# A change to a kernel

A Trainium2 kernel in raw Bass. Each change is traced through the code before it is run; then its result is given, and at the end why.

## The inputs

From the reference program:

~~~python
D_MODEL = 1024
BATCH = 1
SEQ = 1024
DEPTH = 1
EXPAND = 2
D_INNER = EXPAND * D_MODEL
D_CONV = D_INNER // 2
D_RET = D_INNER - D_CONV
RET_HEADS = 4
RET_QK_DIM = 256
RET_V_DIM = D_RET // RET_HEADS
CONV_WIDTH = 31
CHUNK = 128
ROPE_BASE = 10000.0
NORM_EPS = 1e-6
N_IN = 3 * D_CONV + 2 * RET_HEADS * RET_QK_DIM + 2 * D_RET
_first_inputs = first_inputs
_narrow_inputs = first_inputs
CHUNK_2 = 64
D_MIX = D_MODEL
HEAD_DIM = 64
GROUP_W = D_MIX // 4
A_GROUPS = GROUP_W // HEAD_DIM
A_BLOCK = 128
B_HEADS = GROUP_W // HEAD_DIM
B_PREV_CHUNKS = 8
B_BAND = (B_PREV_CHUNKS + 1) * CHUNK_2
REL_CLIP = 128
C_HEADS = GROUP_W // HEAD_DIM
IDX_HEADS = 8
IDX_DIM = 64
TOPK_MAX = 256
Q_BLOCK = 128
T5_BUCKETS = 32
T5_MAX_DIST = 128
N_MEM = 256
M_HEADS = GROUP_W // HEAD_DIM
DEEPNORM_ALPHA = (2 * DEPTH) ** 0.25
DEEPNORM_BETA = (8 * DEPTH) ** -0.25
LN_EPS = 1e-5
D_IN = sum(SPLITS)
_first_inputs_2 = second_inputs
_narrow_inputs_2 = second_inputs
CHUNK_3 = 64
D_FF = 2816
def setup_inputs(seed=0):
    out = dict(first_inputs(seed))
    for name, value in second_inputs(seed + 1).items():
        if name != "x":
            out[name + "_2"] = value
    for name, value in third_inputs(seed + 2).items():
        if name != "x":
            out[name + "_3"] = value
    return out
def setup_inputs(seed=0):
    import zlib
    import numpy as np
    out = dict(_drawn_inputs(seed))
    spreads = {}
    factors = {}
    for name, (base, spread) in spreads.items():
        noise = np.random.default_rng([zlib.crc32(name.encode()), seed]).standard_normal(out[name].shape)
        drawn = base * np.exp(spread * noise) if base else spread * noise
        out[name] = __import__('jax').numpy.asarray(drawn.astype(out[name].dtype))
    for name, factor in factors.items():
        out[name] = (out[name] * factor).astype(out[name].dtype)
    return out
~~~

## The kernel

This version passes the check below. Parts that the changes do not touch are left out, as marked.

~~~python
from contextlib import ExitStack
import numpy as np
import concourse.bass as bass
from concourse import mybir
F32 = mybir.dt.float32
F32R = mybir.dt.float32r
I32 = mybir.dt.int32
ACT = mybir.ActivationFunctionType
ALU = mybir.AluOpType
AXX = mybir.AxisListType.X
P = 128
S = 1024
D = 1024
KT = D // P
TT = S // P
HALF = 512
# ... lines 17 to 20 left out
NEG = -1.0e30
# ... lines 22 to 44 left out
        self.eng, self.sem, self.n = eng, sem, 0
# ... lines 46 to 56 left out
def build(nc, a, out):
    top = ExitStack()
    held = []
    def sem(name):
        held.append(nc.alloc_semaphore(name))
        return held[-1]
    def clear_semaphores(keep=()):
        nc.clear_and_free_semaphores([s for s in held if not any(s is k for k in keep)])
        nc.all_engine_barrier()
        held[:] = list(keep)
    def at(kb, name, shape, dt=F32):
        size = 4 * int(np.prod(shape[1:]))
        assert kb * 1024 + size <= 206 * 1024, (name, kb, size)
        return nc.alloc_sbuf_tensor_at(name, shape, dt, offset=17 * 1024 + int(kb * 1024))
    with top:
        cols = at(0, "cols", [P, N_COLS])
        ident = at(2.5, "ident", [P, P])
# ... lines 74 to 79 left out
        pair = [top.enter_context(nc.psum_tensor(f"pair{i}", [P, 2, HALF], F32)) for i in range(4)]
# ... lines 81 to 115 left out
        with nc.Block() as block:
            @block.sync
            def _(sp):
                sp.dma_start(cols[:], a["cols"]).then_inc(consts_in, 16)
                sp.dma_start(ident[:], a["ident"]).then_inc(consts_in, 16)
# ... lines 121 to 148 left out
            def _(dve):
# ... lines 150 to 177 left out
                for k in range(KT):
# ... lines 179 to 181 left out
                    nc.vector.tensor_tensor(u_lo[:, k, :], u_raw[:, k % 2, :], u_hi[:, k, :].bitcast(F32),
                                            ALU.subtract).then_inc(u_lo_ok, 1)
# ... lines 184 to 224 left out
        def split_tiles(pool, parts, n, ready, hi_ok, split, used, base):
            w_hi, w_lo = parts
            with pool.Fori(0, n // 2) as i:
                for s in range(2):
# ... lines 229 to 234 left out
                    nc.gpsimd.tensor_tensor(w_lo[:, s, :, :], wt[:, s, :, :], w_hi[:, s, :, :].bitcast(F32),
                                            ALU.subtract).then_inc(split, 1)
# ... lines 237 to 255 left out
        def split_rows(pool, parts, n, ready, hi_ok, split, used):
            for n in range(n):
# ... lines 258 to 260 left out
                nc.gpsimd.tensor_tensor(half_slot(parts[0], s), half_slot(wt, s),
                                        ones_col[:].broadcast_to([P, HALF]), ALU.mult).then_inc(hi_ok, 1)
                pool.wait_ge(hi_ok, n + 1)
                nc.gpsimd.tensor_tensor(half_slot(parts[1], s), half_slot(wt, s), half_slot(parts[0], s).bitcast(F32),
                                        ALU.subtract).then_inc(split, 1)
# ... lines 266 to 452 left out
        def first_vector(dve):
# ... lines 454 to 477 left out
            def center():
                dve.wait_ge(mu_mm, 1)
                for k in range(KT):
                    nc.vector.tensor_tensor(cT[:, k, :], cT[:, k, :], flat(pair[2]), ALU.subtract).then_inc(cent_ok, 1)
# ... lines 482 to 495 left out
            def rotate(i):
# ... lines 497 to 507 left out
                nc.vector.tensor_tensor(x1, x1, rot2[:], ALU.subtract).then_inc(rot_step, 1)
                dve.wait_ge(rot_step, i * 6 + 4)
                nc.vector.tensor_tensor(x2, x2, rot1[:], ALU.add).then_inc(rot_step, 1)
            def low_part(n):
                dve.wait_ge(job_hi, n + 1)
                nc.vector.tensor_tensor(slot_view(w_parts[1], n), slot_view(wt, n),
                                        slot_view(w_parts[0], n).bitcast(F32), ALU.subtract).then_inc(job_lo, 1)
# ... lines 515 to 733 left out
        def ret_vector(dve):
            chain = Count(dve, ret_dve)
            def mask(c):
# ... lines 737 to 741 left out
            def point_low(j):
                dve.wait_ge(pw_hi, j + 1)
                nc.vector.tensor_tensor(whole(pw_parts[1], j % 2), whole(wt, j % 2),
                                        whole(pw_parts[0], j % 2).bitcast(F32), ALU.subtract).then_inc(pw_lo, 1)
            dve.wait_ge(ret_in, 32)
            mask(0)
            chain.then(nc.vector.memset(state[:], 0.0))
            for c in range(TT):
# ... lines 750 to 770 left out
                for h in range(HEADS):
                    o = pair[2][:, h // 2, h % 2 * RET_DK:(h % 2 + 1) * RET_DK]
                    nc.vector.tensor_scalar(onorm[:, h, :], o, mv[:, h, 0:1], rs[:, 2, h:h + 1], ALU.subtract,
                                            ALU.mult).then_inc(on_ok, 1)
                if c + 1 < TT:
                    mask(c + 1)
                if 1 <= c <= 4:
                    for k in (2 * c - 2, 2 * c - 1):
                        dve.wait_ge(c_hi_ok, k + 1)
                        nc.vector.tensor_tensor(c_lo[:, k, :], cT[:, k, :], c_hi[:, k, :].bitcast(F32),
                                                ALU.subtract).then_inc(c_lo_ok, 1)
# ... lines 782 to 799 left out
        def project_out(tag, lhs, w_tile, w_order, w_loads, res_src, xt, tmp, small, g_bc, b_bc, g_src, b_src, dst,
# ... lines 801 to 816 left out
            with nc.Block() as block:
                @block.sync
                def _(sp):
# ... lines 820 to 825 left out
                    for t in range(TT):
# ... lines 827 to 829 left out
                        if t + ring < TT:
                            if hT is not None:
# ... lines 832 to 835 left out
                def _(pe):
                    def transposes(t):
# ... lines 838 to 840 left out
                        for k in range(KT):
                            last = nc.tensor.transpose(pair[2][:, k // 4, k % 4 * P:(k % 4 + 1) * P],
                                                       xt[:, t % ring, k * P:(k + 1) * P], ident[:])
                        last.then_inc(tr_mm, 1)
                    def product(n, k, t, h):
                        bank = pair[t % 2][:, h, :]
                        if split:
                            return products(bank, [x[:, k, t * P:(t + 1) * P] for x in split["x"]],
                                            [w[:, k, h * HALF:(h + 1) * HALF] for w in split["w"]], n, nk)
                        return nc.tensor.matmul(bank, lhs(k, t), w_tile(k)[:, h * HALF:(h + 1) * HALF],
# ... lines 851 to 865 left out
                    for t in range(2, TT):
# ... lines 867 to 871 left out
                        if hT is not None:
# ... lines 873 to 875 left out
                    if hT is not None:
# ... lines 877 to 882 left out
                def _(act):
# ... lines 884 to 894 left out
                    for t in range(TT):
# ... lines 896 to 902 left out
                        if t and hT is not None:
                            evacuate(act, t - 1)
                    if hT is not None:
                        evacuate(act, TT - 1)
                @block.vector
                def _(dve):
                    chain = Count(dve, own)
                    if split:
                        for n, k in enumerate(w_order):
                            dve.wait_ge(part_hi, 2 * n + 1)
                            nc.vector.tensor_tensor(split["w"][1][:, k, :], w_tile(k),
                                                    split["w"][0][:, k, :].bitcast(F32), ALU.subtract).then_inc(part_lo, 1)
                            dve.wait_ge(part_hi, 2 * n + 2)
                            nc.vector.tensor_tensor(split["x"][1][:, k, :], split["raw"][:, k, :],
                                                    split["x"][0][:, k, :].bitcast(F32), ALU.subtract).then_inc(part_lo, 1)
                    dve.wait_ge(vec_in, 16 * len(vecs))
                    def low_part(t):
                        dve.wait_ge(tr_ok, t + 1)
                        nc.vector.tensor_tensor(hT[1][:, :, t * P:(t + 1) * P],
                                                flat(pair[2]).rearrange("p (k s) -> p k s", s=P),
                                                hT[0][:, :, t * P:(t + 1) * P].bitcast(F32),
                                                ALU.subtract).then_inc(lo_ok, 1)
                    for t in range(TT):
# ... lines 926 to 942 left out
                        for h in range(2):
                            chain.mark(nc.vector.bn_stats(st[:, 6 * h:6 * h + 6], x_[:, h * HALF:(h + 1) * HALF]))
# ... lines 945 to 947 left out
                        chain.then(nc.vector.scalar_tensor_tensor(x_, x_, mv_[:, 0:1], g_bc[:], ALU.subtract, ALU.mult))
# ... lines 949 to 969 left out
        ch_hi, ch_lo, ch_mm, ch_out, h2_lo_ok = (sem(x) for x in ("ch_hi", "ch_lo", "ch_mm", "ch_out", "h2_lo_ok"))
# ... lines 971 to 978 left out
        NK = 2 * KT
# ... lines 980 to 989 left out
        def out_lows(dve, upto):
            for n in range(at_low[0], min(upto, N_STEPS)):
                k = K_ORDER[n % NK]
                dve.wait_ge(wo_hi_ok, n + 1)
                nc.vector.tensor_tensor(wo_parts[1][:, n % 2, :], wo_raw[:, n % 2, :],
                                        wo_parts[0][:, n % 2, :].bitcast(F32), ALU.subtract).then_inc(wo_lo_ok, 1)
                if n < NK:
                    x = x_parts(k)
                    dve.wait_ge(x_hi_ok, n + 1)
                    nc.vector.tensor_tensor(x[1][:, k % KT, :], (ycT if k < KT else yrT)[:, k % KT, :],
                                            x[0][:, k % KT, :].bitcast(F32), ALU.subtract).then_inc(x_lo_ok, 1)
# ... lines 1001 to 1044 left out
        def out_tensor(pe):
            def transposes(t):
# ... lines 1047 to 1049 left out
                for k in range(KT):
                    last = nc.tensor.transpose(pair[1][:, k // 4, k % 4 * P:(k % 4 + 1) * P],
                                               xo[t % 3][:, k * P:(k + 1) * P], ident[:])
                last.then_inc(tr_mm, 1)
            for n in range(N_STEPS):
# ... lines 1055 to 1061 left out
                for j, t in enumerate(O_GROUPS[g]):
# ... lines 1063 to 1068 left out
                    for h in range(2):
                        last = products(bank_of[j][:, h, :],
                                        [x[:, k % KT, t * P:(t + 1) * P] for x in x_parts(k)],
                                        [w[:, n % 2, h * HALF:(h + 1) * HALF] for w in wo_parts], i, NK)
# ... lines 1073 to 1090 left out
        def out_scalar(act):
# ... lines 1092 to 1112 left out
            for g, tokens in enumerate(O_GROUPS):
                at0 = NK * (g + 1)
                highs(at0 + 2)
# ... lines 1116 to 1118 left out
                for j, t in enumerate(tokens):
# ... lines 1120 to 1124 left out
                    if j == 1:
                        highs(at0 + 3)
                act.wait_ge(sq_done, tokens[-1] + 1)
                nc.scalar.activation(sd1, ssq, ACT.Sqrt, bias=eps6[:], scale=1.0 / D).then_inc(rms_ok, 1)
                highs(at0 + 6)
# ... lines 1130 to 1133 left out
                for j, t in enumerate(tokens):
                    highs(at0 + 12 + j)
# ... lines 1136 to 1139 left out
        def out_vector(dve):
# ... lines 1141 to 1148 left out
            def normalize(j, t):
# ... lines 1150 to 1152 left out
                for h in range(2):
                    nc.vector.bn_stats(st1[:, j, 6 * h:6 * h + 6], xo[j][:, h * HALF:(h + 1) * HALF]).then_inc(bn_ok, 1)
                dve.wait_ge(bn_ok, 2 * (t + 1))
                nc.vector.bn_aggr(mv1[:, j, :], st1[:, j, :]).then_inc(bnv_ok, 1)
            def center(j, t):
                dve.wait_ge(bnv_ok, t + 1)
                nc.vector.scalar_tensor_tensor(xo[j][:], xo[j][:], mv1[:, j, 0:1], lg_bc[:], ALU.subtract,
# ... lines 1160 to 1164 left out
            def low_part(t):
                dve.wait_ge(tr_ok, t + 1)
                nc.vector.tensor_tensor(h2_parts[1][:, :, t * P:(t + 1) * P],
                                        flat(pair[1]).rearrange("p (k s) -> p k s", s=P),
                                        h2_parts[0][:, :, t * P:(t + 1) * P].bitcast(F32),
                                        ALU.subtract).then_inc(h2_lo_ok, 1)
# ... lines 1171 to 1173 left out
            for g, tokens in enumerate(O_GROUPS):
                at0 = NK * (g + 1)
# ... lines 1176 to 1179 left out
                out_lows(dve, at0 + 1)
                add(0, tokens[0])
                out_lows(dve, at0 + 2)
                for j, t in enumerate(tokens[1:]):
                    add(j + 1, t)
                out_lows(dve, at0 + 3)
# ... lines 1186 to 1190 left out
                for j, t in enumerate(tokens):
                    normalize(j, t)
                    out_lows(dve, at0 + 4 + j)
                for j, t in enumerate(tokens):
                    center(j, t)
                    if j == 1:
                        out_lows(dve, at0 + 7)
# ... lines 1198 to 1200 left out
                for j, t in enumerate(tokens):
                    finish(j, t)
                    out_lows(dve, at0 + 8 + j)
# ... lines 1204 to 1228 left out
        def row_buffers(n):
            width = N_R2 - NR0 if n else NR0
            return (at(116 + KT * width / 256, f"row_hi{n}", [P, KT, width], F32R),
# ... lines 1232 to 1237 stand in the diff
        ch_part_hi = [at(kb, f"ch_hi{i}", [P, KT, P], F32R) for i, kb in enumerate((177, 104, 108, 176.5, 180.5))]
        mem_in, kv_mm, kv_ok, memT_mm, memT_ok = (sem("mem_in"), sem("kv_mm"), sem("kv_ok"), sem("memT_mm"),
                                                  sem("memT_ok"))
# ... lines 1241 to 1243 left out
        corner_set, counts_ok, step_ok, cand_ok, thr_ok, tie_step = (sem("top_" + x) for x in (
# ... lines 1245 to 1247 left out
        logits = [(t, g) for t in range(2, TT) for g in range(8)]
        groups = [("iq", 4, ACT.Identity, 0.125), ("ik", 1, ACT.Identity, 1.0), ("cg", 2, ACT.Silu, 1.0),
                  ("a_u", 2, ACT.Gelu_apprx_tanh, 1.0), ("a_g", 2, ACT.Silu, 1.0), ("bq", 2, ACT.Identity, 0.125),
# ... lines 1251 to 1256 stand in the diff
        mixedT = at(52, "mixedT", [P, KT, S])
        wsT = at(136, "wsT", [P, HEADS, P])
        a_row = at(138, "a_row", [1, HEADS * P])
# ... lines 1260 to 1278 left out
        def channel_step(pe, n, i):
            h, k = divmod(i, KT)
            if i == 0:
                pe.wait_ge(ch_lo, n + 1)
                used = [m for m in range(n) if CH_PAIR[m] == CH_PAIR[n]]
                if used:
                    pe.wait_ge(ch_out, used[-1] + 1)
            last = products(pair[CH_PAIR[n]][:, h, :], [ch_hi_of(n)[:, k, :], ch_part_lo[n % 3][:, k, :]],
                            [x[:, k, h * HALF:(h + 1) * HALF] for x in h2_parts], k, KT)
# ... lines 1288 to 1292 left out
        def mix_sync(sp):
# ... lines 1294 to 1299 left out
            sp.wait_ge(relu_ok, len(logits))
            sp.wait_ge(acc_ok, len(logits))
# ... lines 1302 to 1309 left out
            for n in range(10, N_CH):
                channel_weights(sp, n)
        def mix_gpsimd(pool):
            for n in range(N_CH):
                pool.wait_ge(ch_hi, n + 1)
                nc.gpsimd.tensor_tensor(ch_part_lo[n % 3][:], ch_raw[n % 3], ch_hi_of(n)[:].bitcast(F32),
                                        ALU.subtract).then_inc(ch_lo, 1)
            pool.wait_ge(ch_mm, N_CH)
# ... lines 1318 to 1325 left out
        def mix_tensor(pe):
            def row_projection(step, n):
                c0, c1 = row_columns(n)
                pe.wait_ge(row_lo, step + 1)
                pe.wait_ge(b_in, 16)
                for t in range(TT):
# ... lines 1332 to 1334 left out
                    bank = row_bank(j)[:, 0:c1 - c0]
# ... lines 1336 to 1338 left out
                    nc.tensor.matmul(bank, ones_row[:], b_row[:, c0:c1], start=False, stop=True).then_inc(row_mm, 1)
            for n in (3, 4):
                for h in range(2):
                    channel(pe, n, h)
            pe.wait_ge(ch_out, 3)
            row_projection(0, 1)
# ... lines 1345 to 1350 stand in the diff
                    pe.wait_ge(relu_ok, n - 1)
                for c0 in range(0, (t + 1) * P, HALF):
                    w = min(HALF, (t + 1) * P - c0)
                    for r in (0, 64):
                        last = nc.tensor.matmul(pair[(n + r // 64) % 3][:, c0 // HALF, 0:w],
                                                chT[chan("iq", g // 2)][r:r + 64, t * P:(t + 1) * P],
# ... lines 1357 to 1363 stand in the diff
            pe.wait_ge(ch_out, 7)
            row_projection(1, 0)
            pe.wait_ge(mem_in, 48)
            for m in range(2):
                for k in range(KT):
                    last = nc.tensor.transpose(pair[1 + m][:, k // 4, k % 4 * P:(k % 4 + 1) * P],
                                               mem_sb[:, m, k * P:(k + 1) * P], ident[:])
# ... lines 1371 to 1389 left out
            pe.wait_ge(ch_out, 18)
# ... lines 1391 to 1405 left out
            for n in range(SGU_AT, N_CH):
# ... lines 1407 to 1410 left out
        def mix_scalar(act):
# ... lines 1412 to 1414 left out
            def evacuate(n):
                o, func, scale = channels[n]
                act.wait_ge(ch_mm, n + 1)
                nc.scalar.activation(chT[o][:], flat(pair[CH_PAIR[n]]), func, bias=col("b_in_2", o),
                                     scale=scale).then_inc(ch_out, 1)
            def row_evacuation(step, n):
                c0, c1 = row_columns(n)
                for t in range(TT):
                    j = step * TT + t
                    act.wait_ge(row_mm, j + 1)
                    nc.scalar.activation(row2[:, t, c0:c1], row_bank(j)[:, 0:c1 - c0], ACT.Copy).then_inc(row_ok, 1)
# ... lines 1426 to 1439 left out
            for n, (t, g) in enumerate(logits):
                act.wait_ge(lg_mm, n + 1)
                if n >= 2:
                    act.wait_ge(acc_ok, n - 1)
                w = (t + 1) * P
# ... lines 1445 to 1451 stand in the diff
            act.wait_ge(ch_mm, 7)
            channel_high(act, 8)
            evacuate(6)
            row_evacuation(1, 0)
# ... lines 1456 to 1465 left out
            for n in range(7, N_CH):
                act.wait_ge(ch_mm, n + 1)
                if n + 2 < N_CH:
# ... lines 1469 to 1474 left out
            for n in range(LATE, N_CH):
                evacuate(n)
        def mix_vector(dve):
            chain = Count(dve, a_own)
            def row_low(step, n):
                dve.wait_ge(row_hi, step + 1)
                nc.vector.tensor_tensor(w_row[n][2][:], w_row[n][1][:], w_row[n][0][:].bitcast(F32),
                                        ALU.subtract).then_inc(row_lo, 1)
            def gate_statistics():
# ... lines 1484 to 1493 left out
                for t in range(TT):
                    chain.mark(nc.vector.scalar_tensor_tensor(row2[:, t, 0:MEM], row2[:, t, 0:MEM], mva[:, t, 0:1],
                                                              a_g_bc[:], ALU.subtract, ALU.mult))
# ... lines 1497 to 1503 left out
            def gate_product(c):
                dve.wait_ge(a_mm, c + 1)
                dve.wait_ge(ch_out, 9)
                u = chT[chan("a_u", c)][:]
                nc.vector.tensor_tensor(u, flat(pair[c]), u, ALU.mult).then_inc(a_mul, 1)
            def scores(t):
                return choice[:, SC_AT[t]:SC_AT[t] + (t + 1) * P]
            def count(n, t, least, op):
                w, at0 = (t + 1) * P, 6 * n + t - 2
                if at0 >= 2:
                    dve.wait_ge(counts_ok, at0 - 1)
                nc.vector.tensor_scalar(counted[:, t % 2, 0:w], scores(t), least, None, op, ALU.add,
                                        accum_out=found[:, t - 2:t - 1]).then_inc(counts_ok, 1)
# ... lines 1517 to 1522 stand in the diff
                                    ALU.mult).then_inc(iws_ok, 1)
            dve.wait_ge(iws_ok, 1)
            for n, (t, g) in enumerate(logits):
                w = (t + 1) * P
                sc = scores(t)
                dve.wait_ge(relu_ok, n + 1)
                if g == 0:
                    nc.vector.tensor_scalar(sc, relu[:, n % 2, 0:w], iws[:, t, g:g + 1], None,
                                            ALU.mult).then_inc(acc_ok, 1)
                else:
                    dve.wait_ge(acc_ok, n)
                    nc.vector.scalar_tensor_tensor(sc, relu[:, n % 2, 0:w], iws[:, t, g:g + 1], sc, ALU.mult,
# ... lines 1535 to 1537 left out
            dve.wait_ge(acc_ok, len(logits))
            for t in range(2, TT):
                last = nc.vector.memset(choice[0:64, SC_AT[t] + t * P + 64:SC_AT[t] + (t + 1) * P], 0.98 * LOWEST)
# ... lines 1541 to 1547 left out
            nc.vector.tensor_scalar(thr, found, TOPK - 0.5, 1.0, ALU.is_ge, ALU.subtract).then_inc(thr_ok, 1)
# ... lines 1549 to 1567 left out
                if n in (26, 28):
                    gate_product((n - 26) // 2)
            dve.wait_ge(thr_ok, 32)
            for t in range(2, TT):
# ... lines 1572 to 1577 stand in the diff
            least, room = top_i[:, 0, t - 2:t - 1].bitcast(F32), top_f[:, 1, t - 2:t - 1]
            dve.wait_ge(tie_step, n + 1)
            if i == 0:
                nc.vector.tensor_scalar(x, sc, least, None, ALU.is_equal).then_inc(tie_step, 1)
            elif i == 1:
                nc.vector.tensor_tensor_scan(out=x, data0=ones_col[:].broadcast_to([P, (t + 1) * P]), data1=x, initial=0.0,
                                             op0=ALU.mult, op1=ALU.add).then_inc(tie_step, 1)
            elif i == 2:
                nc.vector.tensor_scalar(x, x, room, None, ALU.is_le).then_inc(tie_step, 1)
            elif i == 3:
                nc.vector.scalar_tensor_tensor(x, sc, least, x, ALU.is_ge, ALU.mult).then_inc(tie_step, 1)
# ... lines 1589 to 1595 stand in the diff
        small_x = at(177, "small_x", [P, 32])
        nmax, sums, mx, rsum = small_x[:, 0:4], small_x[:, 4:12], small_x[:, 12:16], small_x[:, 16:24]
        sums_rep = at(178, "sums_rep", [P, 2, 2, 64])
        gated_rep = at(179, "gated_rep", [P, 2, P])
        def chan_keys(name):
            return lambda h: chT[chan(name, h // 2)][64 * (h % 2):64 * (h % 2) + 64, :]
        def row_values(name):
            at0 = R2[name][0]
            return lambda kt, h: row2[:, kt, at0 + h * 64:at0 + (h + 1) * 64]
        s_x, pt_x = at(36, "s_x", [P, 4, BAND]), at(5, "pt_x", [P, 4, BAND])
        s_c, pt_c = at(100, "s_c", [P, 4, S]), at(20, "pt_c", [P, 4, S])
        group_m = {"q": chan("mq"), "gate": chan("mg"), "out": 6, "span": lambda t: (0, 2), "bias": None, "mask": None,
                   "keys": lambda h: kmT[64 * (h % 2):64 * (h % 2) + 64, h // 2, :],
                   "v": lambda kt, h: vm[:, kt, h * 64:(h + 1) * 64], "s": s_x, "pt": pt_x}
        group_b = {"q": chan("bq"), "gate": chan("bg"), "out": 2, "span": lambda t: (max(0, t - 4), min(t + 1, 5)),
                   "bias": lambda h, t, w: bias_b[h // 2][:, h % 2, BAND - w:BAND], "mask": lambda t: None,
                   "keys": chan_keys("bk"), "v": row_values("bv"), "s": s_x, "pt": pt_x}
        group_c = {"q": chan("cq"), "gate": chan("cg"), "out": 4, "span": lambda t: (0, t + 1),
                   "bias": lambda h, t, w: t5[:, h, S - w:S],
                   "mask": lambda t: choice[:, SC_AT[t]:SC_AT[t] + (t + 1) * P] if t >= 2 else None,
                   "keys": chan_keys("ck"), "v": row_values("cv"), "s": s_c, "pt": pt_c}
        at_items = [(g, t, p) for g in (group_m, group_b, group_c) for t in range(TT) for p in range(2)]
        N_ITEMS, FIRST_B, FIRST_C = len(at_items), 2 * TT, 4 * TT
        def width(n):
            return at_items[n][0]["span"](at_items[n][1])[1] * P
        units = []
        last_unit = []
        for n in range(N_ITEMS):
            tiles = width(n) // P
            for hh in range(2):
                units += [(n, hh, k0, min(4, tiles - k0)) for k0 in range(0, tiles, 4)]
# ... lines 1627 to 1629 left out
        biased = [0]
        for n in range(N_ITEMS):
            biased.append(biased[-1] + (2 if at_items[n][0]["bias"] else 0))
        at_bias = [sem(f"at_bias{i}") for i in range(2)]
        at_c, atsc_mm, drained, maxed, sc_max, ex_ok = (sem("at_" + x) for x in (
            "t5", "sc", "drained", "maxed", "max", "exp"))
# ... lines 1636 to 1646 stand in the diff
            return (n % 2,)
        def free_when(n):
            users = [m for m in range(n) if set(score_banks(m)) & set(score_banks(n))]
            return users[-1] if users else None
        def score_view(n, hh):
            b = score_banks(n)
            return flat(pair[hh])[:, b[0] * HALF:b[0] * HALF + width(n)]
        def attend_sync(sp):
            sp.wait_ge(ch_mm, N_CH)
# ... lines 1656 to 1659 left out
            sp.wait_ge(mixed_ok, FIRST_C)
            for k in range(2):
                sp.dma_start(w_o2[:, k, :], a["w_out2"][:, k, :]).then_inc(wo2_early, 16)
        def attend_tensor(pe):
            def scores(n):
# ... lines 1665 to 1667 left out
                if before is not None:
                    if at_items[before][0]["bias"]:
                        pe.wait_ge(drained, biased[before + 1])
                    else:
                        pe.wait_ge(ex_ok, 2 * before + 2)
                for c0 in range(0, width(n), HALF):
                    w = min(HALF, width(n) - c0)
                    for hh in range(2):
                        r = 64 * hh
# ... lines 1677 to 1683 stand in the diff
                for u in units_of[n]:
                    _, hh, k0, count = units[u]
                    pe.wait_ge(ex_ok, 2 * n + hh + 1)
                    if u >= 2:
                        pe.wait_ge(pt_ok, u - 1)
                    for k in range(count):
                        last = nc.tensor.transpose(t_bank[u % 2][:, k * P:(k + 1) * P],
                                                   at_items[n][0]["s"][:, n % 2 * 2 + hh, (k0 + k) * P:(k0 + k + 1) * P],
                                                   ident[:])
                    last.then_inc(attr_mm, 1)
            def values(n):
# ... lines 1695 to 1699 left out
                for k in range(tiles):
                    for hh in range(2):
                        last = nc.tensor.matmul(o_slot(n)[64 * hh:64 * hh + 64, :], g["v"](first + k, 2 * p + hh),
                                                g["pt"][:, n % 2 * 2 + hh, k * P:(k + 1) * P],
                                                start=(k == 0), stop=(k == tiles - 1))
# ... lines 1705 to 1714 stand in the diff
                    values(n - 2)
        def attend_scalar(act):
            def exponent(n, hh):
                g, t, p = at_items[n]
                s_ = g["s"][:, n % 2 * 2 + hh, 0:width(n)]
                act.wait_ge(sc_max, 2 * n + hh + 1)
                if g["bias"] is None and n >= 2:
                    act.wait_ge(attr_mm, last_unit[n - 2])
                nc.scalar.activation(s_, s_ if g["bias"] else score_view(n, hh), ACT.Exp,
                                     bias=nmax[:, n % 2 * 2 + hh:n % 2 * 2 + hh + 1],
                                     accum_out=sums[:, n % 4 * 2 + hh:n % 4 * 2 + hh + 1]).then_inc(ex_ok, 1)
            def copies(n, hh):
                for u in units_of[n]:
                    _, h_, k0, count = units[u]
                    if h_ != hh:
# ... lines 1730 to 1733 left out
                    nc.scalar.activation(at_items[n][0]["pt"][:, n % 2 * 2 + hh, k0 * P:(k0 + count) * P],
                                         t_bank[u % 2][:, 0:count * P], ACT.Copy).then_inc(pt_ok, 1)
            for n in range(N_ITEMS + 1):
                for hh in range(2):
                    if n >= 1:
                        copies(n - 1, hh)
                    if n < N_ITEMS:
                        exponent(n, hh)
        def attend_vector(dve):
            def maxima(n, hh):
                g, t, p = at_items[n]
                w, i = width(n), n % 2 * 2 + hh
                s_, p_, m_ = g["s"][:, i, 0:w], score_view(n, hh), mx[:, i:i + 1]
                dve.wait_ge(atsc_mm, 2 * n + hh + 1)
# ... lines 1748 to 1762 stand in the diff
                        dve.wait_ge(drained, biased[n] + hh + 1)
# ... lines 1764 to 1771 stand in the diff
                    dve.wait_ge(pv_mm, n - 1)
                at0 = n % 4 * 2
                nc.vector.reciprocal(rsum[:, at0:at0 + 2], sums[:, at0:at0 + 2]).then_inc(inv_sums, 1)
                dve.wait_ge(inv_sums, n + 1)
                nc.vector.tensor_copy(sums_rep[:, n % 2, :, :], rsum[:, at0:at0 + 2].rearrange(
# ... lines 1777 to 1786 left out
            for n in range(N_ITEMS + 3):
                if n == FIRST_B:
                    for i, b in enumerate(bias_b):
                        dve.wait_ge(at_bias[i], 16)
                        nc.vector.memset(b[0:64, :, BAND - 64:BAND], NEG)
                        nc.vector.memset(b[64:128, :, 0:64], NEG).then_inc(corner_ok, 1)
                    dve.wait_ge(corner_ok, 2)
                if n == FIRST_C:
                    dve.wait_ge(at_c, 16)
                    nc.vector.memset(t5[0:64, :, S - 64:S], NEG).then_inc(corner_ok, 1)
                    dve.wait_ge(corner_ok, 3)
                if n < N_ITEMS:
                    maxima(n, 0)
                if 0 <= n - 1 < N_ITEMS:
                    reciprocals(n - 1)
                if n < N_ITEMS:
# ... lines 1803 to 1810 stand in the diff
                first_sync(sp)
                ret_sync(sp)
                out_sync(sp)
                mix_sync(sp)
# ... lines 1815 to 1859 left out
        vi = at(116, "vi", [P, TT, HALF])
# ... lines 1861 to 1867 left out
        with nc.Block() as block:
# ... lines 1869 to 1902 left out
            def _(dve):
# ... lines 1904 to 1906 left out
                own.then(nc.vector.tensor_tensor(lbs[:, 1, :], lb0, lbs[:, 0, :], ALU.subtract))
                own.then(nc.vector.tensor_tensor(lbs[:, 2, :], lb1, lbs[:, 0, :], ALU.subtract))
# ... lines 1909 to 1917 left out
                for g, w in enumerate(POOL_WINDOWS):
# ... lines 1919 to 1922 left out
                    while m < w:
# ... lines 1924 to 1927 left out
                    step.then(nc.vector.tensor_tensor(x[:, 0:16], win[1 - i][:, 16:32], x[:, 0:16], ALU.subtract))
                    step.then(nc.vector.scalar_tensor_tensor(x[:, 16:], win[i][:, 32:], 1.0 / w, x[:, 16:], ALU.mult,
                                                             ALU.subtract))
# ... lines 1931 to 1941 left out
        def upto(n, which):
            return sum(which(kind) for _, kind in items[:n + 1])
# ... lines 1944 to 1951 left out
        with nc.Block() as block:
# ... lines 1953 to 1977 left out
            def _(pe):
                for g in range(4):
                    for h in range(2):
                        last = nc.tensor.matmul(pair[g][:, h, :], pool_w[:, g, :], p3[:, g, h * HALF:(h + 1) * HALF],
                                                start=True, stop=True)
                    last.then_inc(pool_mm, 1)
        with nc.Block() as block:
            @block.vector
            def _(dve):
                def merge(n):
# ... lines 1988 to 1994 left out
                    m_ = masks[:, lev:lev + 1, :].broadcast_to([P, TT, P])
                    nc.vector.copy_predicated(score[:, h, :].rearrange("p (c s) -> p c s", s=P), m_,
                                              flat(pair[n % 4]).rearrange("p (c s) -> p c s", s=P)).then_inc(merged, 1)
                for n in range(len(items) + 3):
                    if n < len(items) and has_diff(items[n][1]):
# ... lines 2000 to 2008 left out
                        nc.vector.tensor_tensor(e, b, b[:, :, m - 1:m].broadcast_to([P, S // size, size]),
                                                ALU.subtract).then_inc(diff_ok, 1)
# ... lines 2011 to 2057 left out
            def _(pe):
                for n, (h, kind) in enumerate(items):
# ... lines 2060 to 2072 left out
                    for c in range(TT):
                        tok = slice(c * P, (c + 1) * P)
                        o = bank[:, c // 4, c % 4 * P:(c % 4 + 1) * P]
                        if kind == "end":
                            last = nc.tensor.transpose(o, ke[:, n % 2, tok], ident[:])
# ... lines 2078 to 2092 left out
        with nc.Block() as block:
# ... lines 2094 to 2098 left out
            def _(pe):
                def transposes(c):
# ... lines 2101 to 2103 left out
                    for h in range(HEADS):
                        last = nc.tensor.transpose(pair[2][:, 0, h * P:(h + 1) * P], on3[:, h, :], ident[:])
# ... lines 2106 to 2242 left out
        g_parts = (at(32, "g_hi", [P, 2, HALF], F32R), at(36, "g_lo", [P, 2, HALF], F32R))
# ... lines 2244 to 2254 left out
        with nc.Block() as block:
# ... lines 2256 to 2275 left out
            def _(act):
                act.dma_start(lg_d[:], bcast(a["ln2_g"], 0, D)).then_inc(dn_vec, 16)
                act.dma_start(lb_d[:], bcast(a["ln2_b"], 0, D)).then_inc(dn_vec, 16)
                def high_parts(g, i):
                    for s in range(2):
# ... lines 2281 to 2283 left out
                        nc.scalar.activation(g_parts[0][:, s, :], gT[:, bass.ds(i * 2 + s, 1), g * HALF:(g + 1) * HALF]
# ... lines 2285 to 2297 left out
            def _(pool):
                for g in range(2):
                    with pool.Fori(0, FT // 2) as i:
                        for s in range(2):
                            pool.wait_ge(dn_hi_ok, i * 4 + (g * 2 * FT + 2 * s + 2))
                            nc.gpsimd.tensor_tensor(dn_parts[1][:, s, :, :], wt[:, s, :, :],
                                                    dn_parts[0][:, s, :, :].bitcast(F32),
                                                    ALU.subtract).then_inc(dn_lo_ok, 1)
                            nc.gpsimd.tensor_tensor(g_parts[1][:, s, :],
                                                    gT[:, bass.ds(i * 2 + s, 1), g * HALF:(g + 1) * HALF]
                                                    .rearrange("p o s -> p (o s)"),
                                                    g_parts[0][:, s, :].bitcast(F32),
                                                    ALU.subtract).then_inc(dn_lo_ok, 1)
# ... lines 2311 to 2384 left out
def shape_constants():
# ... lines 2386 to 2391 left out
    mask = np.where(i[None, None, :] >= i[:, None, None], gamma[None, :, None] ** -(i[:, None, None] + 1.0), 0.0)
# ... lines 2393 to 2409 left out
    cut = np.cumsum([0, 256, 256, 256, 256, 256, 256, 256, 256, 256, 256, 256, 512, 64, 8, 256, 256])
# ... lines 2411 to 2462 left out
~~~

## The check

Each version is built for the chip and then run in the instruction-level simulator with its race detector on. The run must end, and the outputs must be finite and agree with the reference within bounds. A version can fail by a data race, a semaphore race, a deadlock, NaN or inf, wrong values, a read of memory that it has not written, or a refusal by the build. The simulator fills memory that was never written with NaN and refuses most reads of bytes that still belong to an earlier tile.

## Change 1, to the kernel above

~~~diff
--- before.py
+++ after.py
@@ -1232,6 +1232,8 @@
                     at(116, f"row_raw{n}", [P, KT, width]), at(116, f"row_lo{n}", [P, KT, width], F32R))
         w_row = [row_buffers(n) for n in range(2)]
         SC_AT = {t: sum((u + 1) * P for u in range(2, t)) for t in range(2, TT)}
+        ident_r = at(15, "ident_r", [P, P], F32R)
+        choice_r = at(184.5, "choice_r", [P, sum((u + 1) * P for u in range(2, TT))], F32R)
         choice = at(184.5, "choice", [P, sum((u + 1) * P for u in range(2, TT))])
         ch_raw = [wt[:, 0, :, :], wt[:, 1, :, :], at(201, "ch_raw", [P, KT, P])[:]]
         ch_part_lo = [at(kb, f"ch_lo{i}", [P, KT, P], F32R) for i, kb in enumerate((5, 9, 201))]
@@ -1251,6 +1253,7 @@
                   ("bk", 2, ACT.Identity, 1.0), ("bg", 2, ACT.Silu, 1.0), ("cq", 2, ACT.Identity, 0.125),
                   ("ck", 2, ACT.Identity, 1.0), ("mq", 2, ACT.Identity, 0.125), ("mg", 2, ACT.Silu, 1.0)]
         channels = [(chan(name, i), func, scale) for name, count, func, scale in groups for i in range(count)]
+        N_TIES, TIES_AHEAD = 6 * (TT - 2), 24
         N_CH, LATE, FILL = len(channels), 21, (5, 6)
         SGU_AT = 19
         CH_PAIR = [2, 0, 3, 1, 2, 3, 3] + [n % 4 for n in range(7, SGU_AT)] + [2, 3, 0, 1, 2, 3]
@@ -1345,6 +1348,7 @@
             pe.wait_ge(ch_out, 5)
             pe.wait_ge(row_ok, TT)
             at_fill = 0
+            logit_cols = [sum(logits[m][0] - 1 for m in range(0, n + 1, 2)) for n in range(0, len(logits), 2)]
             for n in range(0, len(logits), 2):
                 t, g = logits[n]
                 if n >= 2:
@@ -1357,7 +1361,7 @@
                                                 chT[chan("ik")][r:r + 64, c0:c0 + w], start=True, stop=True)
                         if c0 + w == (t + 1) * P:
                             last.then_inc(lg_mm, 1)
-                while at_fill < (n + 2) * 4 * KT // len(logits):
+                while at_fill < 4 * KT * logit_cols[n // 2] // logit_cols[-1]:
                     channel_step(pe, FILL[at_fill // (2 * KT)], at_fill % (2 * KT))
                     at_fill += 1
             pe.wait_ge(relu_ok, len(logits))
@@ -1445,7 +1449,7 @@
                 nc.scalar.activation(relu[:, n % 2, 0:w], flat(pair[n % 3])[:, 0:w], ACT.Relu).then_inc(relu_ok, 1)
                 if n == 16:
                     row_high(1, 0)
-                if n == 24:
+                if n == 35:
                     act.wait_ge(ch_mm, 6)
                     channel_high(act, 7)
                     evacuate(5)
@@ -1517,6 +1521,7 @@
             for n, o in enumerate(QB):
                 last = nc.vector.tensor_scalar(col("b_in_2", o), col("b_in_2", o), 0.125, None, ALU.mult)
             last.then_inc(bq_ok, 1)
+            nc.vector.tensor_copy(ident_r[:], ident[:]).then_inc(ident_ok, 1)
             row_low(0, 1)
             dve.wait_ge(row_ok, TT)
             nc.vector.tensor_scalar(iws[:], row2[:, :, R2["iw"][0]:N_R2], float(8 ** -0.5), None,
@@ -1572,6 +1577,8 @@
                 count(32, t, thr[:, t - 2:t - 1].bitcast(F32), ALU.is_gt)
             dve.wait_ge(counts_ok, 6 * 33)
             nc.vector.tensor_scalar(room, found, -1.0, float(TOPK), ALU.mult, ALU.add).then_inc(tie_step, 1)
+            for n in range(TIES_AHEAD):
+                tie_operation(dve, n)
         def tie_operation(dve, n):
             t, i = 2 + n // 6, n % 6
             sc, x = choice[:, SC_AT[t]:SC_AT[t] + (t + 1) * P], tie[:, 0:(t + 1) * P]
@@ -1589,7 +1596,8 @@
             elif i == 4:
                 nc.vector.scalar_tensor_tensor(sc, sc, least, x, ALU.is_gt, ALU.max).then_inc(tie_step, 1)
             else:
-                nc.vector.tensor_scalar(sc, sc, 1.0, -NEG, ALU.subtract, ALU.mult).then_inc(tie_step, 1)
+                nc.vector.tensor_scalar(choice_r[:, SC_AT[t]:SC_AT[t] + (t + 1) * P], sc, 1.0, -NEG, ALU.subtract,
+                                        ALU.mult).then_inc(tie_step, 1)
         bias_b = [at(201, "bias_b0", [P, 2, BAND]), at(46, "bias_b1", [P, 2, BAND])]
         t5 = at(84, "t5", [P, HEADS, S])
         w_o2 = at(116, "w_o2", [P, KT, D])
@@ -1636,11 +1644,13 @@
         attr_mm, pt_ok, pv_mm, inv_sums, rs_ok, rep_ok, mixed_ok, corner_ok = (sem("at_" + x) for x in (
             "tr", "pt", "pv", "inv", "rs", "rep", "mixed", "corner"))
         wo2_early = sem("wo2_early")
+        ident_ok = sem("ident_ok")
         def o_slot(m):
             return pair[3][:, m % 2, 0:P]
         def rep_slot(m):
             return pair[3][:, m % 2, P:2 * P]
-        N_TIES = 6 * (TT - 2)
+        def on_tensor(n):
+            return n >= FIRST_C + 4
         def score_banks(n):
             if width(n) > HALF:
                 return (0, 1)
@@ -1677,7 +1687,14 @@
                         last = nc.tensor.matmul(pair[hh][:, score_banks(n)[c0 // HALF], 0:w],
                                                 chT[g["q"] + p][r:r + 64, t * P:(t + 1) * P],
                                                 g["keys"](2 * p + hh)[:, first * P + c0:first * P + c0 + w],
-                                                start=True, stop=True)
+                                                start=True, stop=not (hh == 0 and on_tensor(n)))
+                        if hh == 0 and on_tensor(n):
+                            if c0 == 0:
+                                pe.wait_ge(tie_step, 1 + 6 * (t - 1))
+                                pe.wait_ge(ident_ok, 1)
+                            at0 = SC_AT[t] + c0
+                            last = nc.tensor.matmul(pair[0][:, score_banks(n)[c0 // HALF], 0:w], ident_r[:],
+                                                    choice_r[:, at0:at0 + w], start=False, stop=True)
                         if c0 + w == width(n):
                             last.then_inc(atsc_mm, 1)
             def transposes(n):
@@ -1705,10 +1722,12 @@
                 pe.wait_ge(rs_ok, n + 1)
                 nc.tensor.transpose(rep_slot(n), sums_rep[:, n % 2, :, :].rearrange("p h d -> p (h d)"),
                                     ident[:]).then_inc(pv_mm, 1)
-            pe.wait_ge(ch_out, N_CH)
+            pe.wait_ge(ch_out, N_CH - 2)
             for n in range(N_ITEMS + 2):
                 if n < N_ITEMS:
                     scores(n)
+                if n == 0:
+                    pe.wait_ge(ch_out, N_CH)
                 if 0 <= n - 1 < N_ITEMS:
                     transposes(n - 1)
                 if n >= 2:
@@ -1748,15 +1767,15 @@
                 if n >= 2:
                     dve.wait_ge(ex_ok, 2 * (n - 2) + hh + 1)
                 if g["bias"] is None:
-                    nc.vector.reduce_max(m_, p_, AXX).then_inc(maxed, 1)
+                    nc.vector.tensor_reduce(nmax[:, i:i + 1], p_, op=ALU.max, axis=AXX, negate=True).then_inc(sc_max, 1)
                 else:
                     if n >= 2:
                         dve.wait_ge(attr_mm, last_unit[n - 2])
                     bias, mask = g["bias"](2 * p + hh, t, w), g["mask"](t)
-                    if mask is None:
+                    if hh == 0 or mask is None:
                         nc.vector.tensor_tensor_reduce(out=s_, in0=p_, in1=bias, scale=1.0, scalar=LOWEST,
                                                        op0=ALU.add, op1=ALU.max, accum_out=m_).then_inc(maxed, 1)
-                        dve.wait_ge(maxed, 2 * n + hh + 1)
+                        dve.wait_ge(maxed, biased[n] + hh + 1)
                         dve.sem_inc(drained, 1)
                     else:
                         nc.vector.tensor_tensor(s_, p_, bias, ALU.add).then_inc(drained, 1)
@@ -1764,8 +1783,8 @@
                         dve.wait_ge(tie_step, 1 + 6 * (t - 1))
                         nc.vector.tensor_tensor_reduce(out=s_, in0=s_, in1=mask, scale=1.0, scalar=LOWEST,
                                                        op0=ALU.add, op1=ALU.max, accum_out=m_).then_inc(maxed, 1)
-                dve.wait_ge(maxed, 2 * n + hh + 1)
-                nc.vector.tensor_scalar(nmax[:, i:i + 1], m_, -1.0, None, ALU.mult).then_inc(sc_max, 1)
+                    dve.wait_ge(maxed, biased[n] + hh + 1)
+                    nc.vector.tensor_scalar(nmax[:, i:i + 1], m_, -1.0, None, ALU.mult).then_inc(sc_max, 1)
             def reciprocals(n):
                 dve.wait_ge(ex_ok, 2 * n + 2)
                 if n >= 2:
@@ -1803,8 +1822,8 @@
                     maxima(n, 1)
                 if n >= 3:
                     mix(n - 3)
-                if n < N_TIES:
-                    tie_operation(dve, n)
+                if TIES_AHEAD + n < N_TIES:
+                    tie_operation(dve, TIES_AHEAD + n)
         with nc.Block() as block:
             @block.sync
             def _(sp):
~~~

### Trace

1. The diff in order.
- New tensors `ident_r` (15 KiB, 512 B) and `choice_r` (184.5 KiB, the same bytes as `choice`).
- `N_TIES, TIES_AHEAD` become 36 and 24, defined earlier.
- `logit_cols` replaces the linear pacing of `channel_step` fills between logit pairs on the PE.
- The ACT trip that evacuates channel 5 moves from `n == 24` to `n == 35`.
- `ident_r` is copied on DVE in `mix_vector`, with `ident_ok`.
- 24 tie operations move into `mix_vector`; operation 5 writes `choice_r`.
- `on_tensor` makes the PE add the mask for hh = 0.
- The first `ch_out` wait in `attend_tensor` falls to `N_CH - 2`.
- The maxima use a negated reduce for unbiased items, and `maxed` is recounted by `biased`.
- The remaining 12 tie operations run in `attend_vector`.

2. Tensors. `choice_r` has 33·128 = 4224 columns, 16896 B, so it ends at 201 KiB exactly as `choice` does. `ident_r` lies at 15 to 15.5 KiB; `pt_x` holds 5 to 15 and `pt_c` starts at 20. The lines that place `tie` and other small buffers near there are left out, so nothing is concluded about those neighbours.

3. PE fill pacing. `logits` has t = 2..7 and g = 0..7, 48 entries, visited by pairs n = 0, 2, ..., 46. Each pair adds t - 1, and there are four pairs per t. The cumulative values are 4 after t = 2, 12 after t = 3, 24 after t = 4, 40 after t = 5, 60 after t = 6 and 84 after t = 7. With KT = 8 the target is `4 * KT * logit_cols[n // 2] // logit_cols[-1]`, that is 32·c // 84.
- First trip, n = 0: c = 1, target 0, no step.
- Second trip, n = 2: c = 2, target 0.
- Trip n = 30: c = 40, 1280 // 84 = 15, so steps 0..14 are issued.
- Trip n = 32: t = 6, c = 45, 1440 // 84 = 17, so steps 15 and 16 are issued.
- Last trip, n = 46: c = 84, target 32.

4. What step 16 does. `FILL[16 // 16]` is FILL[1] = 6 and `16 % 16` is 0, so the call is `channel_step(pe, 6, 0)`. With i == 0 it waits `ch_lo` ≥ 7 and then looks at `CH_PAIR[m] == CH_PAIR[n]`. CH_PAIR begins [2, 0, 3, 1, 2, 3, 3], so channel 6 is on pair 3, and `used` is [2, 5]. The PE executes `pe.wait_ge(ch_out, used[-1] + 1)`, which is `ch_out` ≥ 6. The question is who raises `ch_out` to 6, and whether that happens while the PE stands here.

5. The ACT side. `evacuate` increments `ch_out` once per channel. The PE passed `pe.wait_ge(ch_out, 5)` before the logit loop, for channels 0..4. Channel 5 cannot have been evacuated earlier, since its own matmuls are steps 0..15 of this fill and `evacuate(n)` waits `ch_mm` ≥ n + 1. The printed `evacuate(5)` now stands under `if n == 35:`, after the relu of n = 35. `evacuate(6)` comes after the loop.

6. Can ACT reach n = 35? Each trip starts with `act.wait_ge(lg_mm, n + 1)`. When the PE is in the fill of trip n = 32, it has issued the logits of 32 and 33, so `lg_mm` reaches 34. ACT finishes n = 32 and n = 33; at n = 34 it needs `lg_mm` ≥ 35. That increment is on the logit matmul of PE trip n = 34, behind the fill of trip 32 in the PE's program order. So PE waits for `ch_out` 6, ACT waits for `lg_mm` 35, and each needs the other. The other engines do not break it: DVE only raises `acc_ok` from relu results, and GpSimd only `ch_lo`.

7. The same count for the old code. The old target was (n + 2)·32 // 48. At n = 22 it is 16, so step 16 is not issued; at n = 24 it is 17, after the logits of 24 and 25 put `lg_mm` at 26. ACT at n = 24 needs only 25, so `evacuate(5)` was reachable. The old pacing and trip agreed; the new pacing crosses 16 at n = 32, whereas trip 35 would need the crossing at PE trip 34 at the earliest. The integer division confirms it: 32·45 = 1440 and 17·84 = 1428. If the target were 16 at n = 32 the cycle would not form, but it is 17.

8. The remaining places.
- `on_tensor`: n ≥ 36 means t ≥ 2 in group C. The PE wait is 7 for t = 2 and 37 for t = 7; `tie_step` ends at 1 + 36 = 37. The identity matmul accumulates with `start=False` into the bank the first matmul started, and `atsc_mm` follows it. The Trainium skill's TensorE page has matmuls start and complete in program order, so this add lands second.
- `choice_r` is written under that name by tie operation 5 over every column the PE reads, before the `tie_step` value awaited.
- `maxed`: group M gives none, B and C give two per item, so `biased[n] + hh + 1` matches. `nmax` is reused only after the `ex_ok` wait for n - 2.
- `ch_out` ≥ 23 covers channels 0..22, so `mq` (21, 22) is ready and pairs 0 and 1 are evacuated; channels 23 and 24 use pairs 2 and 3, while item 0 writes pairs 0 and 1.
- `ident_ok` is bound before the blocks call these closures, and its increment precedes any use.

9. Weighing. The only fault found is the cycle of steps 4 to 6. It depends on no timing: the program order on PE and on ACT and fixed semaphore counts force it in every schedule, well before the attention phase. Placement of `tie` and of neighbours of `ident_r` stays unseen. The forecast is a run that stops with PE waiting on `ch_out` 6 and ACT waiting on `lg_mm` 35.

Verdict before the run: it deadlocks (chance of passing: 3 in 100).

### Result

The version deadlocked.

~~~text
DeadlockException: Deadlock detected!
simulate(): machine quiescent with 54 timeline(s) still parked — deadlock:
  core 0 I-12034: parked on SemWait { wait: SyncWait { sync_type: semaphore, id: 207, ant_name: Some("relu_ok"), wait_mode: sem_ge_imm, wait_value: Some(35), wait_reg: None }, receive_overhead_ns: 11 }
  core 0 I-13914: parked on SemWait { wait: SyncWait { sync_type: semaphore, id: 158, ant_name: Some("ch_hi"), wait_mode: sem_ge_imm, wait_value: Some(8), wait_reg: None }, receive_overhead_ns: 35 }
  core 0 I-6119: parked on SemWait { wait: SyncWait { sync_type: semaphore, id: 161, ant_name: Some("ch_out"), wait_mode: sem_ge_imm, wait_value: Some(6), wait_reg: None }, receive_overhead_ns: 29 }
[cut]
~~~

## Why change 1 failed

Another version passed the same check. Against the failing version:

~~~diff
--- before.py
+++ after.py
@@ -1361,7 +1361,7 @@
                                                 chT[chan("ik")][r:r + 64, c0:c0 + w], start=True, stop=True)
                         if c0 + w == (t + 1) * P:
                             last.then_inc(lg_mm, 1)
-                while at_fill < 4 * KT * logit_cols[n // 2] // logit_cols[-1]:
+                while at_fill < 4 * KT * (logit_cols[n // 2] - 6) // (logit_cols[-1] - 6):
                     channel_step(pe, FILL[at_fill // (2 * KT)], at_fill % (2 * KT))
                     at_fill += 1
             pe.wait_ge(relu_ok, len(logits))
@@ -1449,7 +1449,7 @@
                 nc.scalar.activation(relu[:, n % 2, 0:w], flat(pair[n % 3])[:, 0:w], ACT.Relu).then_inc(relu_ok, 1)
                 if n == 16:
                     row_high(1, 0)
-                if n == 35:
+                if n == 33:
                     act.wait_ge(ch_mm, 6)
                     channel_high(act, 7)
                     evacuate(5)
@@ -1620,7 +1620,7 @@
                    "keys": chan_keys("bk"), "v": row_values("bv"), "s": s_x, "pt": pt_x}
         group_c = {"q": chan("cq"), "gate": chan("cg"), "out": 4, "span": lambda t: (0, t + 1),
                    "bias": lambda h, t, w: t5[:, h, S - w:S],
-                   "mask": lambda t: choice[:, SC_AT[t]:SC_AT[t] + (t + 1) * P] if t >= 2 else None,
+                   "mask": lambda t: choice_r[:, SC_AT[t]:SC_AT[t] + (t + 1) * P].bitcast(F32) if t >= 2 else None,
                    "keys": chan_keys("ck"), "v": row_values("cv"), "s": s_c, "pt": pt_c}
         at_items = [(g, t, p) for g in (group_m, group_b, group_c) for t in range(TT) for p in range(2)]
         N_ITEMS, FIRST_B, FIRST_C = len(at_items), 2 * TT, 4 * TT
~~~

The PE and ACT programs wait on each other. The new pacing `4 * KT * logit_cols[n // 2] // logit_cols[-1]` gives 32·45 // 84 = 17 at trip n = 32, so step 16, `channel_step(pe, 6, 0)`, is issued there. Channels 5 and 6 share pair 3, so it waits for `ch_out` ≥ 6. Only `evacuate(5)` supplies that, now under `if n == 35:`. At this point `lg_mm` is 34; ACT finishes n = 33 and, at n = 34, needs 35, which PE's next trip would supply.

The message fits. I-6119 is parked on `ch_out` ≥ 6. The wait on `relu_ok` ≥ 35 is likely DVE's at n = 34, and the one on `ch_hi` ≥ 8 is likely GpSimd's, since `channel_high(act, 7)` sits in the same late branch. ACT's own park is not in the printed part.

The repaired pacing gives 32·39 // 78 = 16 at n = 32, which completes channel 5 without issuing step 16, and 18 at n = 34. `if n == 33:` then evacuates channel 5 in time. By the counts either edit alone breaks this cycle (not run). The passing version has both. Its third edit, to `group_c`'s `mask`, is used only in the attention phase and has no part in this cycle; the runs do not show whether it was needed.

The rule comes from the code: each engine runs its own program in order, and the counts cannot be met. A chip would hang too: the Trainium skill's page on hangs names unsatisfiable semaphore waits as a cause.

The trace in hindsight. The forecast was right. Steps 3 to 6 decided it: target 17 at n = 32, `used` = [2, 5], the wait for `ch_out` 6, and ACT held at `lg_mm` 35 with 34 given. Step 7 even names the value the repair reaches: "If the target were 16 at n = 32 the cycle would not form".

Step 9 forecasts ACT waiting on `lg_mm` 35. That park is cut from the message, though `relu_ok` stuck below 35 agrees with it.

Step 2 left the neighbours of `ident_r` open on left-out lines. The deadlock itself does not settle that; the passing version keeps the same placement and passes. No second fault was named. Step 8 checks the PE's reads of `choice_r` but not DVE's hh = 1 read of the same bytes under the name `choice`, which the third edit changes; the failing run stopped before reaching it.

To carry over. When matmul steps are re-paced inside another engine's handshake loop, compute the trip at which a step first needs a drained bank, and check that the draining engine reaches its evacuation with only the increments issued by then.
